# A change to a kernel

A Trainium2 kernel in raw Bass. Each change is traced through the code before it is run; then its result is given, and at the end why.

## The inputs

From the reference program:

~~~python
D_MODEL = 1024
BATCH = 1
SEQ = 512
DEPTH = 2
N_MIXERS = 2
N_NSA_LAYERS = (DEPTH + 1) // 2
N_HGRN_LAYERS = DEPTH // 2
NSA_HEADS = 16
NSA_KV_GROUPS = 4
NSA_GROUP_SIZE = NSA_HEADS // NSA_KV_GROUPS
NSA_HEAD_DIM = D_MODEL // NSA_HEADS
NSA_Q_DIM = NSA_HEADS * NSA_HEAD_DIM
NSA_KV_DIM = NSA_KV_GROUPS * NSA_HEAD_DIM
NSA_IN_DIM = NSA_Q_DIM + 6 * NSA_KV_DIM + 3 * NSA_HEADS
CMP_BLOCK = 32
CMP_STRIDE = 16
SEL_BLOCK = 64
N_SELECT = 8
WINDOW = 512
Q_BLOCK = 32
FORCED_SCORE = 1.0e4
REL_BUCKETS = 32
REL_MAX_DISTANCE = 1024
HGRN_EXPAND = 128
HGRN_HEADS = D_MODEL // HGRN_EXPAND
HGRN_KEY_DIM = HGRN_EXPAND
HGRN_VALUE_DIM = D_MODEL // HGRN_HEADS
HGRN_F_DIM = HGRN_HEADS * HGRN_KEY_DIM
HGRN_IN_DIM = 2 * HGRN_F_DIM + 2 * D_MODEL
HGRN_CHUNK = 32
MOE_GROUPS = 4
MOE_EXPERTS_PER_GROUP = 4
MOE_EXPERTS = MOE_GROUPS * MOE_EXPERTS_PER_GROUP
MOE_TOP_K = 2
MOE_FF = 512
MOE_ROW_BLOCK = 128
NORM_EPS = 1e-6
HEAD_DIM = 64
D_FF = 2752
A_HEADS = 6
A_WIDTH = 384
def setup_inputs(seed=0):
    out = dict(first_inputs(seed))
    for name, value in second_inputs(seed + 1).items():
        if name != "x":
            out[name + "_2"] = value
    return out
def setup_inputs(seed=0):
    import zlib
    import numpy as np
    out = dict(_drawn_inputs(seed))
    spreads = {}
    factors = {'norm_g': 3.33,
     'nsa_q_gain': 8.0,
     'nsa_k_gain': 8.0,
     'nsa_cmp_pe': 6.578,
     'hgrn_lower_bounds': 7.655,
     'hgrn_out_gain': 6.9,
     'ffn1_norm_2': 3.292,
     'rwkv_a0_2': 2.866,
     'rwkv_k_k_2': 8.0,
     'rwkv_k_a_2': 4.81,
     'rwkv_ln_w_2': 5.805,
     'rwkv_ln_b_2': 8.0,
     'rwkv_vres_mu_2': 44.427,
     'rwkv_v0_2': 67.989,
     'dsa_kv_norm_2': 8.0,
     'ffn2_norm_2': 4.671,
     'final_norm_2': 22.117}
    for name, (base, spread) in spreads.items():
        noise = np.random.default_rng([zlib.crc32(name.encode()), seed]).standard_normal(out[name].shape)
        drawn = base * np.exp(spread * noise) if base else spread * noise
        out[name] = jnp.asarray(drawn.astype(out[name].dtype))
    for name, factor in factors.items():
        out[name] = (out[name] * factor).astype(out[name].dtype)
    return out
~~~

## The kernel

This version passes the check below. Parts that the changes do not touch are left out, as marked.

~~~python
from contextlib import ExitStack
from itertools import chain
import numpy as np
import concourse.bass as bass
from concourse import mybir
ALU = mybir.AluOpType
ACT = mybir.ActivationFunctionType
F32 = mybir.dt.float32
F32R = mybir.dt.float32r
I32 = mybir.dt.int32
AX = mybir.AxisListType.X
NEG = -1.0e30
# ... lines 13 to 15 left out
SLOT = 4096
ARENA = 26240
# ... lines 18 to 23 stand in the diff
         ("vmu", 1), ("w0", 6), ("a0", 6), ("lora", 768), ("kk", 6), ("ka", 6), ("rk", 6), ("lnw", 6),
# ... lines 25 to 49 left out
    def mark(self, *key):
        self.n += self.step
        if key:
            self.table[key] = self.n
        return self.sem, self.step
    def also(self, *key):
        self.table[key] = self.n
    def at(self, *key):
        return self.sem, self.table[key] if self.final else 0
# ... lines 59 to 61 left out
    def wait_ge(self, sem, value):
        if value > self.known.get(id(sem), 0):
            self.known[id(sem)] = value
            self.e.wait_ge(sem, value)
    def chain(self):
        self.wait_ge(self.sem, self.n)
class Count:
    def op(self, *args, **kw):
        return self
    then_inc = wait_ge = dma_start = indirect_dma_start = matmul = transpose = activation = op
# ... lines 72 to 81 left out
    def take(self, key, *ends):
        i = self.n % len(self.bufs)
        self.n += 1
        self.place[key], self.before_it[key], self.ends[i] = i, self.ends[i], ends
        return self.bufs[i]
    def buf(self, key):
        return self.bufs[self.place.get(key, 0)]
    def before(self, key):
        return [signal.at(*event) for signal, *event in self.before_it[key]]
# ... lines 91 to 93 left out
def by_halves(x):
    return x.rearrange("p (a b) -> p b a", a=2)
def by_pairs(x):
    return x.rearrange("p (b a) -> p a b", a=2)
def in_halves(x):
    return x.rearrange("p (a b) -> p a b", a=2)
# ... lines 100 to 110 left out
def build(nc, T, out):
    ctx = ExitStack()
    with ctx:
# ... lines 114 to 117 left out
        def both(name, n):
            with nc.sbuf_tensor(name, [128, n], F32) as a:
                pass
            return a, sb(name + "_r", [128, n], F32R)
        slot_bufs = [sb(f"slot{i}", [128, SLOT])[:, :] for i in range(NSLOT)]
        xT = sb("xT", [128, 8, 512])
        hflat, hflat_r = both("hT", 4096)
# ... lines 125 to 129 left out
        modv = sb("modv", [128, 4, 24])
# ... lines 131 to 134 left out
        arena, arena_r = both("arena", ARENA)
        psum = [ctx.enter_context(nc.psum_tensor(f"ps{i}", [128, 512], F32)) for i in range(8)]
        rdram = nc.dram_tensor("rdram", (16, 640), F32).ap()
        skew = nc.dram_tensor("skew", (16, 128 * 641), F32).ap()
        hrow = nc.dram_tensor("hrow", (512, 1024), F32).ap()
        yrow = [nc.dram_tensor(f"yrow{i}", (NB * 128, 1024), F32).ap() for i in range(2)]
        pe, act, dve, pool = (Engine(sem(f"{n}_done")) for n in ("pe", "act", "dve", "pool"))
        sp = Engine(sem("sp_none"))
        weights_in = [Signal(sem(f"weights_in{i}"), 16) for i in range(NSLOT + 5)]
        consts_in, x_in, inputs_in = (Signal(sem(n), 16) for n in ("consts_in", "x_in", "inputs_in"))
# ... lines 145 to 149 left out
        rows_out = [Signal(sem(f"rows_out{i}"), 16) for i in range(2)]
        combined = [Signal(sem(f"combined{i}"), 16) for i in range(8)]
# ... lines 152 to 167 left out
            def take(self, key, *ends):
                return all_banks.take((self.stage, key), *ends)
            def buf(self, key):
                return all_banks.buf((self.stage, key))
            def before(self, key):
                return all_banks.before((self.stage, key))
# ... lines 174 to 183 left out
            def r(self, *shape):
                self.at += -self.at % 64
                return self.f(*shape, of=arena_r)
            def f(self, *shape, of=arena):
                n = int(np.prod(shape))
                assert self.at + n <= self.end, (self.at, n, self.end)
                ap = of[:, self.at:self.at + n]
                self.at += n
                if len(shape) == 2:
                    ap = ap.rearrange("p (a b) -> p a b", a=shape[0])
                if len(shape) == 3:
                    ap = ap.rearrange("p (a b c) -> p a b c", a=shape[0], b=shape[1])
                return ap
# ... lines 197 to 199 left out
        def cn(name):
            o, w = COFF[name]
            return const[:, o:o + w]
        ident, ones, blk = cn("ident"), cn("ones"), cn("blk")
# ... lines 204 to 262 left out
        def lin3_pe(p, c, ps, pieces, name, count, rh, rl, end, kt=8, ready=None, first=0, stacked=False):
# ... lines 264 to 305 left out
        def tok3_pe(p, c, ps, pieces, name, width, rh, rl, end, ready=None):
# ... lines 307 to 324 left out
        def busy_pe(p, bank, count):
            for _ in range(count):
                p.matmul(bank, ident, const[:, 0:bank.shape[-1]], start=True, stop=True, skip_group_check=True)
# ... lines 328 to 339 left out
        def rms_act(a, name, ps, m, dst, bias=None, split=False):
# ... lines 341 to 476 left out
        early, late = adas[0:4], adas[4:]
# ... lines 478 to 533 left out
        ar = Arena()
        Rb = ar.f(16, 512)
        pre.slices = [(arena[:, 4096 + i * SLOT:4096 + (i + 1) * SLOT], weights_in[NSLOT + i]) for i in range(4)]
        ar = Arena(20480)
        pre.sq, pre.rs, pre.tmp = [ar.f(512), ar.f(512)], ar.f(512), [ar.f(512), ar.f(512)]
# ... lines 539 to 541 left out
        pre.ps = Banks("pre")
# ... lines 543 to 637 left out
        ar = Arena()
        ar.at = 8192
        nsa.hl = Arena().r(8, 512)
        nsa.q = ar.f(8, 512)
        nsa.ks, nsa.kw = ar.f(2, 512), ar.f(2, 512)
# ... lines 643 to 648 left out
        mark = ar.at
# ... lines 650 to 654 left out
        nsa.ps = Banks("nsa")
# ... lines 656 to 851 left out
        ar.at = mark
        att = Stage("att")
        att.scores = ring([ar.f(2, 512) for _ in range(4)])
        att.turned = ring([ar.f(2, 512) for _ in range(3)])
# ... lines 856 to 858 left out
        att.ps = banks(0, 1, 2, 3, 4, 5)
        att.ada = banks(6)
        att.out = banks(7)
        att.lo = arena_r[:, 8192:12288].rearrange("p (k t) -> p k t", k=8)
# ... lines 863 to 981 left out
        def att_dve(v, cuts):
# ... lines 983 to 1022 left out
            def scale(u):
# ... lines 1024 to 1106 left out
        def res_dve(v, m, gate, moe):
            edge(dve, m.name)
            route_early_dve(v, moe)
            for i in range(8):
# ... lines 1111 to 1116 left out
                v.scalar_tensor_tensor(out=in_halves(xT[:, i, :]), in0=by_pairs(m.ps.buf((m.name, "out", i))),
                                       scalar=gate[:, i:i + 1],
                                       in1=in_halves(xT[:, i, :]), op0=ALU.mult, op1=ALU.add).then_inc(*dve.mark(m.name, "out", i))
        def moe_plan(l, resid):
# ... lines 1121 to 1127 left out
            m.first, m.second = banks(3), banks(4)
# ... lines 1129 to 1131 left out
            m.ext = [ar.f(SLOT) for _ in range(4)]
            m.rows = by4(m.ext[2])
            m.lg = ar.f(4, 20)
            m.root, m.rs, m.warm = ar.f(4), ar.f(4), ar.f(1)
# ... lines 1136 to 1142 stand in the diff
            m.row_end = lambda t4, hf: (act if t4 else dve).at(m.name, "row", t4, hf)
# ... lines 1144 to 1152 left out
            m.Lt = arena_r[:, ar.at:ar.at + 1024].rearrange("p (a b) -> p a b", a=8)
            assert ar.at + 1024 <= 5 * 4096
            m.xg = [ar.f(1024) for _ in range(2)]
            m.xh, m.xl = ([hflat_r[:, o:o + 1024] for o in (h, 2048 + h)] for h in (0, 1024))
            m.gsb = [ar.f(512) for _ in range(2)]
            m.spare = arena[:, ar.at:ar.at + 512]
# ... lines 1159 to 1164 stand in the diff
            m.steps = [[(t - 1, part, j) for part in range(2) for j in range(4) if 0 <= t - 1 < NB]
# ... lines 1166 to 1168 left out
            m.w = ring(list(zip(slot_bufs + m.ext[0:3], weights_in)))
            m.ps = Banks(m.name)
            m.yd = yrow[l]
            m.l = l
            return m
        def moe_sp(s, m):
# ... lines 1175 to 1200 left out
            for eng in (pe, act, dve):
                sp.wait_ge(*eng.at(n, "cuts used"))
# ... lines 1203 to 1260 left out
        def moe_pe(p, m):
# ... lines 1262 to 1303 left out
            pe.wait_ge(*dve.at(n, "first block"))
# ... lines 1305 to 1339 left out
            def up(b):
                xh, xl = m.xh[b % 2], m.xl[b % 2]
                for side, end in ((0, (act, n, "silu", b)), (1, (dve, n, "gated", b))):
# ... lines 1343 to 1345 left out
                    for j in range(4):
# ... lines 1347 to 1351 left out
                        for u in range(2):
                            k, cs = 2 * j + u, slice(u * 512, u * 512 + 512)
                            ks = slice(k * 128, k * 128 + 128)
                            p.matmul(bank, xh[:, ks], by_halves(hi[:, cs]), start=k == 0, stop=False, skip_group_check=True)
                            p.matmul(bank, xl[:, ks], by_halves(hi[:, cs]), start=False, stop=False, skip_group_check=True)
                            t = p.matmul(bank, xh[:, ks], by_halves(lo[:, cs]), start=False, stop=k == 7, skip_group_check=True)
# ... lines 1358 to 1364 stand in the diff
                pe.wait_ge(*dve.at(n, "a lo", b))
                for k in range(4):
# ... lines 1367 to 1370 left out
                    ks = slice(k * 128, k * 128 + 128)
                    for hf in range(2):
                        cs = slice(hf * 512, hf * 512 + 512)
                        p.matmul(bank[hf], ah[:, ks], by_halves(hi[:, cs]), start=k == 0, stop=False, skip_group_check=True)
                        p.matmul(bank[hf], al[:, ks], by_halves(hi[:, cs]), start=False, stop=False, skip_group_check=True)
# ... lines 1376 to 1385 stand in the diff
                    up(t - 1)
                if t == 1:
# ... lines 1388 to 1407 stand in the diff
            n = m.name
# ... lines 1409 to 1412 left out
        def route_tile_act(a, m, k):
            n = m.name
            act.wait_ge(*m.resid(k))
            a.activation(m.h[:, k, :], xT[:, k, :], ACT.Identity, scale=Acol[:, m.j, k:k + 1]).then_inc(*act.mark(n, "h", k))
            if k > 1:
                act.wait_ge(*pool.at(n, "sum", k - 2))
            a.activation(m.sq[k % 2], xT[:, k, :], ACT.Square).then_inc(*act.mark(n, "sq", k))
# ... lines 1420 to 1431 left out
        def moe_act(a, m, norm=None, cuts=None):
# ... lines 1433 to 1442 left out
            act.wait_ge(*pe.at(n, "cuts used"))
# ... lines 1444 to 1446 left out
            act.wait_ge(*dve.at(n, "second less first"))
            a.activation(m.w2, m.d, ACT.Exp).then_inc(*act.mark(n, "second exp"))
            act.wait_ge(*dve.at(n, "factor"))
            for t4 in range(1, 4):
                for hf in range(2):
                    act.wait_ge(*pe.at(n, "row", t4, hf))
                    a.activation(m.rows[:, t4, hf * 512:hf * 512 + 512], m.rps.buf((t4, hf)), ACT.Copy,
                                 scale=m.rs[:, t4:t4 + 1]).then_inc(*act.mark(n, "row", t4, hf))
            def turned(b, hf):
                return ps.buf(("x", b, hf)) if b else (m.first if hf else m.second).buf(("x", hf))
            def x_hi(b):
                if b > 1:
                    act.wait_ge(*pe.at(n, "used", b - 2, 1, 3))
# ... lines 1460 to 1468 left out
            def silu(b):
                if b > 1:
                    act.wait_ge(*pe.at(n, "a turned", b - 2))
                act.wait_ge(*pe.at(n, "used", b, 0, 3))
                a.activation(m.gsb[b % 2], ps.buf(("up", b, 0)), ACT.Silu).then_inc(*act.mark(n, "silu", b))
            def y(b):
                act.wait_ge(*pe.at(n, "y", b))
                if b > 1:
                    act.wait_ge(*rows_out[b % 2].at(n, b - 2))
                for hf in range(2):
                    a.activation(m.ysb[b % 2][:, hf * 512:hf * 512 + 512], ps.buf(("y", b, hf)), ACT.Copy) \
                        .then_inc(*act.mark(n, "y", b, hf))
# ... lines 1481 to 1486 stand in the diff
                for i in range(len(m.steps[t])):
# ... lines 1488 to 1498 stand in the diff
                    if i == 9 and t == NB:
# ... lines 1500 to 1516 stand in the diff
                for dt in range(8):
                    norm_act(a, norm, dt)
        def route_early_dve(v, m):
            n = m.name
            shift = modv[:, m.j, 0:8]
            v.tensor_tensor(m.shifts, m.router, shift.unsqueeze(2).to_broadcast([128, 8, 20]), ALU.mult).then_inc(*dve.mark())
            v.tensor_tensor(m.diag, ident.unsqueeze(1).to_broadcast([128, 8, 128]),
                            shift.unsqueeze(2).to_broadcast([128, 8, 128]), ALU.mult).then_inc(*dve.mark(n, "shift diagonal"))
        def moe_dve(v, m, norm=None, cuts=None):
# ... lines 1526 to 1529 left out
            def tt(o, x, y, op, *key):
                dve.chain()
                v.tensor_tensor(o, x, y, op).then_inc(*dve.mark(*key))
            def ts(o, x, s1, s2, op0, op1, *key):
# ... lines 1534 to 1538 left out
            def stt(o, x, s1, y, op0, op1, *key):
                dve.chain()
                v.scalar_tensor_tensor(out=o, in0=x, scalar=s1, in1=y, op0=op0, op1=op1).then_inc(*dve.mark(*key))
# ... lines 1542 to 1583 left out
            for hf in range(2):
                hs = slice(hf * 512, hf * 512 + 512)
                dve.wait_ge(*act.at(n, "shift row", hf))
                dve.wait_ge(*pe.at(n, "row", 0, hf))
                v.scalar_tensor_tensor(out=m.rows[:, 0, hs], in0=m.rps.buf((0, hf)), scalar=m.rs[:, 0:1],
                                       in1=m.shift_row[:, hs], op0=ALU.mult, op1=ALU.add).then_inc(*dve.mark(n, "row", 0, hf))
            bank = m.second.buf("ranks")
            dve.wait_ge(*pe.at(n, "ranks"))
            rank, iota = bank[:, 0:64].rearrange("p (a e) -> p a e", a=4), cn("iota")
# ... lines 1593 to 1599 left out
            v.tensor_tensor_scan(m.end, ones[:, 0:16], m.nb, 0.0, ALU.mult, ALU.add).then_inc(*dve.mark())
# ... lines 1601 to 1615 left out
            for jj in range(2):
                tt(m.Rt[:, 4 * jj:4 * jj + 4, :], m.Rt[:, 4 * jj:4 * jj + 4, :].bitcast(F32),
                   cn("tid").unsqueeze(2).to_broadcast([128, 4, NB + 1]), ALU.mult)
            tt(m.Lt, iota.unsqueeze(1).to_broadcast([128, 8, 128]), m.lo.unsqueeze(2).to_broadcast([128, 8, 128]), ALU.is_equal,
# ... lines 1620 to 1623 left out
            tt(m.cmpb, iota[:, 0:nx].unsqueeze(2).to_broadcast([128, nx, 16]), m.end.unsqueeze(1).to_broadcast([128, nx, 16]),
               ALU.is_ge)
            reduce(m.ebf, m.cmpb, ALU.add)
# ... lines 1627 to 1632 stand in the diff
                reduce(m.sg, m.ex, ALU.add)
                invert(m.sg)
                dve.wait_ge(*act.at(n, "second exp"))
                ts(m.d, m.w2, 1.0, None, ALU.add, None)
                invert(m.d)
                tt(m.w1, m.d, m.sg, ALU.mult)
                tt(m.w2, m.w2, m.w1, ALU.mult, n, "mix weights")
            def turned(b, hf):
                return ps.buf(("x", b, hf)) if b else (m.first if hf else m.second).buf(("x", hf))
            def x_lo(b):
                for hf in range(2):
                    hs = slice(hf * 512, hf * 512 + 512)
                    dve.wait_ge(*act.at(n, "x hi", b, hf))
                    v.tensor_tensor(m.xl[b % 2][:, hs], turned(b, hf), m.xh[b % 2][:, hs].bitcast(F32),
                                    ALU.subtract).then_inc(*dve.mark(n, "x lo", b, hf))
# ... lines 1648 to 1651 left out
            def gated(b):
                dve.wait_ge(*act.at(n, "silu", b))
                dve.wait_ge(*pe.at(n, "used", b, 1, 3))
                v.tensor_tensor(m.gsb[b % 2], m.gsb[b % 2], ps.buf(("up", b, 1)), ALU.mult) \
                    .then_inc(*dve.mark(n, "gated", b))
            for t in range(NB + 2):
# ... lines 1658 to 1661 left out
                for i in range(len(m.steps[t])):
# ... lines 1663 to 1671 left out
                    if i == 7 and t == 1:
# ... lines 1673 to 1705 stand in the diff
        def moe_pool(g, m):
# ... lines 1707 to 1709 left out
            for b in range(1, NB):
                if b > 2:
                    pool.wait_ge(*pe.at(n, "x turned", b - 2, 1))
# ... lines 1713 to 1727 stand in the diff
        ar = Arena()
# ... lines 1729 to 1732 left out
        ar = Arena(4 * 4096)
        hg.R0, hg.rows = ar.f(2, 8, 128), ar.f(2, 8, 128)
        hg.spans = Arena(5 * 4096).r(1024)
        ar = Arena(5 * 4096 + 1024)
        hg.places = ar.f(320)
        hg.after, hg.diag1 = hg.places[:, 0:128], hg.places[:, 288:320]
# ... lines 1739 to 1743 left out
        ar = Arena(ARENA - 4096)
        hg.hi, hg.kx = [ar.r(4, 128) for _ in range(2)], [ar.f(512) for _ in range(2)]
        hg.AT, hg.ke, hg.sq, hg.St = ar.f(512), ar.f(384), ar.f(512), [ar.f(128) for _ in range(3)]
        hg.X = [hflat[:, i * 2048:i * 2048 + 2048] for i in range(2)]
        hg.cuts = Cuts("hgrn", [rows_job(T["hgrn"][i], 512) for i in range(4)]
                       + [tiles_job(T["hgrn"][4 + i]) for i in range(4)])
        hg.ps = Banks("hgrn")
# ... lines 1751 to 1771 left out
        def hg_sums_pe(p, m):
# ... lines 1773 to 1784 stand in the diff
            pe.wait_ge(*act.at("hgrn", "x rows"))
            for t4 in range(4):
# ... lines 1787 to 1808 stand in the diff
            v.tensor_tensor(hg.lb, sm("hl0"), sm("hl1"), ALU.max).then_inc(*dve.mark())
            dve.chain()
            v.tensor_tensor(hg.t1, sm("hl0"), hg.lb, ALU.subtract).then_inc(*dve.mark())
            v.tensor_tensor(hg.t2, sm("hl1"), hg.lb, ALU.subtract).then_inc(*dve.mark("hgrn", "bound less top"))
# ... lines 1813 to 1820 left out
            v.tensor_tensor(hg.oml, hg.t1, hg.oml, ALU.mult).then_inc(*dve.mark("hgrn", "bounds"))
        def hg_proj_pe(p):
# ... lines 1823 to 1829 left out
            p.matmul(bank, ones, m.gsb[0], start=True, stop=True, skip_group_check=True).then_inc(*pe.mark("hgrn", "factor"))
# ... lines 1831 to 1836 left out
            for b in range(2):
                for hf in range(2):
# ... lines 1839 to 1842 left out
                    for h in range(4):
                        t = p.matmul(bank[:, h * 128:h * 128 + 128], hg.R0[:, b, 4 * hf + h, :], ident, start=True, stop=True,
# ... lines 1845 to 1850 left out
            lin3_pe(p, hg.cuts, hg.ps, pieces, ("hgrn", "proj"), 16, hTr, hg.hl, lambda i: (act, "hgrn", "proj", i))
# ... lines 1852 to 1858 stand in the diff
                .then_inc(*act.mark("hgrn", "root"))
            for k in range(8):
                act.wait_ge(*dve.at("hgrn", "whole", k))
                a.activation(hTr[:, k, :], hg_tmp(k), ACT.Identity,
                             bias=modv[:, 2, k:k + 1]).then_inc(*act.mark("hgrn", "x hi", k))
# ... lines 1864 to 1867 left out
            for s_ in range(4):
                hs = slice(4 * (s_ % 2), 4 * (s_ % 2) + 4)
# ... lines 1870 to 1880 left out
                for t4 in range(4):
                    if s_ < 2:
                        bank = by4(hg.ps.buf(("hgrn", "f", s_, t4)))
                        act.wait_ge(*pe.at("hgrn", "f", s_))
                        a.activation(chunk_of(hg.L, hs, t4), bank, ACT.Sigmoid).then_inc(*act.mark())
# ... lines 1886 to 1898 left out
                if s_ > 1:
                    act.wait_ge(*dve.at("hgrn", "f", s_ - 2))
                    a.activation(hg.L[:, hs, :], hg.L[:, hs, :], ACT.Ln).then_inc(*act.mark("hgrn", "log", s_ - 2))
# ... lines 1902 to 1910 left out
        def hg_proj_dve(v):
# ... lines 1912 to 1916 left out
            v.tensor_tensor(by4(m.gsb[0]), ident.unsqueeze(1).to_broadcast([128, 4, 128]),
                            hg.rs.unsqueeze(2).to_broadcast([128, 4, 128]), ALU.mult).then_inc(*dve.mark("hgrn", "factor diagonal"))
# ... lines 1919 to 1933 left out
            for s_ in range(4):
                hs = slice(4 * (s_ % 2), 4 * (s_ % 2) + 4)
                for i in range((1, 3, 0, 0)[s_], 8):
                    cut_lo(v, c, 8 * s_ + i + 3)
                if s_ < 2:
                    for t4 in range(4):
# ... lines 1940 to 1944 left out
                        v.tensor_tensor(x, x, hg.rows[:, 1, hs, :], ALU.mult).then_inc(*dve.mark())
                        v.tensor_tensor(k, k, hg.rows[:, 1, hs, :], ALU.mult).then_inc(*dve.mark())
                        dve.chain()
                        v.tensor_tensor(x, x, hg.rows[:, 0, hs, :], ALU.add).then_inc(*dve.mark("hgrn", "f", s_))
# ... lines 1949 to 1953 left out
                        v.tensor_copy(hg.v[:, hs, t4, :], by4(hg.ps.buf(("hgrn", "v", s_ - 2, t4)))) \
# ... lines 1955 to 1959 left out
        def hg_scan_pe(p):
# ... lines 1961 to 2089 left out
            for s, (t, half) in enumerate(hg.parts):
# ... lines 2091 to 2107 left out
                for k in range(4 * half, 4 * half + 4):
                    ks = slice(k % 4 * 128, k % 4 * 128 + 128)
# ... lines 2110 to 2123 left out
        def hg_scan_act(a):
# ... lines 2125 to 2170 left out
            def roots(g):
                hs = slice(16 * g, 16 * g + 16)
# ... lines 2173 to 2183 left out
            def y_hi(h):
                act.wait_ge(*dve.at("hgrn", "y", h))
                a.activation(hg.Lr[:, h, :], hg.q[:, h, :], ACT.Copy).then_inc(*act.mark("hgrn", "y hi", h))
# ... lines 2187 to 2235 left out
        def hg_scan_dve(v):
# ... lines 2237 to 2276 left out
                v.tensor_copy(hg.St[0], bank[:, 0:128]).then_inc(*dve.mark("hgrn", "S", h, 0))
# ... lines 2278 to 2285 left out
                v.tensor_copy(hg.ss[:, 4 * h:4 * h + 4], hg.misc.buf(("sums", h))[:, 0:4]).then_inc(*dve.mark("hgrn", "sums", h))
            def factors(g):
                hs = slice(16 * g, 16 * g + 16)
                dve.wait_ge(*act.at("hgrn", "roots", g))
                v.reciprocal(hg.ss[:, hs], hg.ss[:, hs]).then_inc(*dve.mark("hgrn", "factors", g))
            def y(h):
                dve.wait_ge(*pool.at("hgrn", "gated", h))
                dve.wait_ge(*pe.at("hgrn", "spread", h))
                v.scalar_tensor_tensor(out=hg.q[:, h, :], in0=hg.q[:, h, :], scalar=sm("out_gain"),
                                       in1=hg.misc.buf(("spread", h)), op0=ALU.mult, op1=ALU.mult) \
                    .then_inc(*dve.mark("hgrn", "y", h))
            def y_lo(h):
                dve.wait_ge(*act.at("hgrn", "y hi", h))
                v.tensor_tensor(hg.ktr[:, h, :], hg.q[:, h, :], hg.Lr[:, h, :].bitcast(F32), ALU.subtract) \
                    .then_inc(*dve.mark("hgrn", "y lo", h))
# ... lines 2301 to 2359 left out
                g.tensor_tensor(k, k, hg.ke, ALU.mult).then_inc(*pool.mark("hgrn", "ke", h))
# ... lines 2361 to 2368 left out
                g.tensor_tensor(hg.q[:, h, :], hg.q[:, h, :], hg.g[:, h, :], ALU.mult).then_inc(*pool.mark("hgrn", "gated", h))
# ... lines 2370 to 2515 left out
        def mix_plan(l):
# ... lines 2517 to 2560 left out
            early, late = slot_bufs[1], slot_bufs[0]
# ... lines 2562 to 2640 left out
        def mix_proj_pe(p, m):
# ... lines 2642 to 2646 left out
            for s, i in enumerate(m.order):
# ... lines 2648 to 2667 left out
                elif s == 11:
# ... lines 2669 to 2672 left out
                    for t4 in range(4):
                        ts = slice(t4 * 128, t4 * 128 + 128)
# ... lines 2675 to 2681 left out
        def mix_proj_act(a, m):
            n, c = m.name, m.cuts
            side = index_act(a, m)
            for s in range(len(m.order) + 2):
                first, second = mix_cuts(m, s)
                for i in first:
                    cut_hi(a, c, i)
                if 0 < s <= len(m.order):
                    i = m.order[s - 1]
                    if i is None:
                        for t4 in range(4):
                            act.wait_ge(*pe.at(n, "tok"))
                            a.activation(m.rv[:, t4, :], m.ps.buf((n, "tok", t4))[:, 0:256], ACT.Identity,
                                         scale=rs_col[:, t4:t4 + 1]).then_inc(*act.mark(n, "tok", t4))
# ... lines 2696 to 2735 left out
        def mix_proj_dve(v, m):
# ... lines 2737 to 2767 left out
            for s in range(len(m.order) + 3):
                first, second = mix_cuts(m, s)
# ... lines 2770 to 2942 left out
        def index_act(a, m):
            n = m.name
            u = 0
            for qt in range(1, 4):
                w = (qt + 1) * 128
                for h in range(8):
# ... lines 2949 to 2953 left out
                    a.activation(m.rel[u % 2][:, 0:w], m.ps.buf(("index", qt, h))[:, 0:w], ACT.Relu,
                                 scale=0.125 * 8 ** -0.5).then_inc(*act.mark(n, "relu", qt, h))
# ... lines 2956 to 3123 left out
            def take(key, *end):
                bank = ps.take(key, *end)
                for e in ps.before(key):
                    pe.wait_ge(*e)
                return bank
# ... lines 3129 to 3234 left out
            def tt(o, x, y, op, *key):
                dve.chain()
                v.tensor_tensor(o, x, y, op).then_inc(*dve.mark(*key))
# ... lines 3238 to 3307 left out
            def take(what, end):
                bank = [m.cps.take((what, i, r), end(r)) for r in range(2)]
                for r in range(2):
                    for e in m.cps.before((what, i, r)):
                        pe.wait_ge(*e)
                return bank
# ... lines 3314 to 3436 left out
            def take(key, *end):
                bank = ps.take(key, *end)
                for e in ps.before(key):
                    pe.wait_ge(*e)
                return bank
# ... lines 3442 to 3533 left out
        PARTS = [(j, ks, t) for j in range(2) for ks in ((4, 5, 6, 7), (3, 0, 1, 2)) for t in range(4)]
# ... lines 3535 to 3703 left out
        fin.ps = Banks("fin")
# ... lines 3705 to 3935 left out
    m1 = _rows(a["moe_w1"]).reshape(32, 1, 128, 4096)
    m3 = _rows(a["moe_w3"]).reshape(32, 1, 128, 4096)
    m2 = _rows(a["moe_w2"]).reshape(32, 1, 128, 4096)
# ... lines 3939 to 4009 left out
~~~

## The check

Each version is built for the chip and then run in the instruction-level simulator with its race detector on. The run must end, and the outputs must be finite and agree with the reference within bounds. A version can fail by a data race, a semaphore race, a deadlock, NaN or inf, wrong values, a read of memory that it has not written, or a refusal by the build. The simulator fills memory that was never written with NaN and refuses most reads of bytes that still belong to an earlier tile.

## Change 1, to the kernel above

~~~diff
--- before.py
+++ after.py
@@ -18,6 +18,8 @@
 AEND = ARENA - 2048
 NB = 23
 NE = 16
+TAIL = 2
+NG = NB - TAIL
 SMALL = [("c", 8), ("ada_b", 96), ("norm_g", 32), ("q_gain", 1), ("k_gain", 3), ("pe_k", 32), ("pe_v", 32),
          ("w2k", 128), ("w2v", 128), ("hl0", 8), ("hl1", 8), ("out_gain", 1),
          ("router", 2 * 160), ("f1n", 16), ("mixn", 16), ("f2n", 16), ("finn", 8), ("mu", 20),
@@ -1136,7 +1138,10 @@
             m.mx, m.ex, m.sg, m.oh = ar.f(4), ar.f(4, 4), ar.f(4), ar.f(4, 4)
             m.el, m.eq, m.count, m.fresh = ar.f(4, 4), ar.f(4, 4), ar.f(16), ar.f(16)
             m.o1, m.o2, m.prod = ar.f(4, 4), ar.f(4, 4), ar.f(4, 16)
-            m.m1, m.m2, m.w1, m.w2, m.d = ar.f(4), ar.f(4), ar.f(4), ar.f(4), ar.f(4)
+            m.m1, m.m2, m.w12, m.d = ar.f(4), ar.f(4), ar.f(8), ar.f(4)
+            m.w1, m.w2, m.kept = m.w12[:, 0:4], m.w12[:, 4:8], ar.f(8)
+            m.late, m.lo1, m.late_lo, m.late_w = ar.f(TAIL, 8), ar.f(8), ar.f(TAIL, 8), ar.f(TAIL, 8)
+            m.spot_lo, m.spot_w, m.share = ar.f(TAIL, 4), ar.f(TAIL, 4), ar.f(TAIL)
             m.H, m.pk = ar.f(2, 64), ar.f(2, 64)
             m.in_blocks, m.in_first = ar.f(8), ar.f(4)
             m.M16, m.nb, m.end, m.jump = ar.f(64), ar.f(16), ar.f(16), ar.f(16)
@@ -1159,6 +1164,13 @@
             assert ar.at + 512 <= 5 * 4096 + 1024
             m.ah, m.al = [ar.r(512) for _ in range(2)], [ar.r(512) for _ in range(2)]
             m.ysb = [ar.f(1024) for _ in range(2)]
+            m.spot_r = [ar.r(512) for _ in range(TAIL)]
+            m.spot = m.xg[(NB - 2) % 2].rearrange("p (a b) -> p a b", a=4 * TAIL)
+            m.picked = [m.ext[2][:, i * 1024:i * 1024 + 1024] for i in range(4)] + m.xg \
+                + [hflat[:, o:o + 1024] for o in (1024, 3072)]
+            m.sums = [m.ext[0][:, i * 1024:i * 1024 + 1024] for i in range(4)]
+            m.yh, m.yl = ([arena_r[:, o + i * 1024:o + i * 1024 + 1024] for i in range(TAIL)]
+                          for o in (SLOT, SLOT + 2048))
             cut_r = [arena_r[:, 3 * SLOT:3 * SLOT + 2048], arena_r[:, 3 * SLOT + 2048:4 * SLOT],
                      wbuf_r[:, 0:2048], wbuf_r[:, 2048:4096]]
             m.pairs = ring([(x[:, 0:1024], x[:, 1024:2048]) for x in cut_r])
@@ -1358,7 +1370,7 @@
                         t.then_inc(*pe.mark(n, "used", b, side, j))
             def down(b):
                 ah, al = m.ah[b % 2], m.al[b % 2]
-                bank = [ps.take(("y", b, hf), (act, n, "y", b, hf)) for hf in range(2)]
+                bank = [ps.take(("y", b, hf), (act, n, "y", b, hf) if b < NG else (dve, n, "y lo", b)) for hf in range(2)]
                 for hf in range(2):
                     for e in ps.before(("y", b, hf)):
                         pe.wait_ge(*e)
@@ -1376,10 +1388,34 @@
                         t = p.matmul(bank[hf], ah[:, ks], by_halves(lo[:, cs]), start=False, stop=k == 3, skip_group_check=True)
                     t.then_inc(*pe.mark(n, "used", b, 2, k))
                 pe.also(n, "y", b)
+            def turn_spots():
+                bank = [ps.take(("spot", i), (act, n, "spot", i)) for i in range(TAIL)] + [ps.take("share", (act, n, "share"))]
+                pe.wait_ge(*pool.at(n, "spots"))
+                for i in range(TAIL):
+                    for e in ps.before(("spot", i)):
+                        pe.wait_ge(*e)
+                    for t4 in range(4):
+                        t = p.transpose(bank[i][:, t4 * 128:t4 * 128 + 128], m.spot[:, 4 * i + t4, :], ident)
+                    t.then_inc(*pe.mark(n, "spot turned", i))
+                for e in ps.before("share"):
+                    pe.wait_ge(*e)
+                for i in range(TAIL):
+                    for t4 in range(4):
+                        t = p.matmul(bank[TAIL][:, i:i + 1], m.spot[:, 4 * i + t4, :], m.spot_w[:, i, t4:t4 + 1],
+                                     start=i == 0 and t4 == 0, stop=t4 == 3, skip_group_check=True)
+                t.then_inc(*pe.mark(n, "share"))
+            def put(bank, i, dt, first):
+                ks = slice(dt * 128, dt * 128 + 128)
+                pe.wait_ge(*dve.at(n, "y lo", NG + i))
+                p.matmul(bank, m.yh[i][:, ks], by_halves(m.spot_r[i]), start=first, stop=False, skip_group_check=True)
+                return p.matmul(bank, m.yl[i][:, ks], by_halves(m.spot_r[i]), start=False, stop=i == TAIL - 1,
+                                skip_group_check=True)
             index()
             for t in range(NB + 2):
                 if 1 < t < NB:
                     turn_x(t)
+                if t == NB:
+                    turn_spots()
                 if 1 <= t - 2 < NB - 1:
                     turn_a(t - 2)
                 if 0 <= t - 1 < NB:
@@ -1388,20 +1424,21 @@
                     turn_x(1)
                 if 0 <= t - 2:
                     down(t - 2)
-            out = [[ps.take(("out", hf, i), (dve, n, "out" if hf else "half", 2 * i + 1)) for i in range(4)] for hf in range(2)]
-            for hf in range(2):
-                for i in range(4):
-                    for e in ps.before(("out", hf, i)):
+            out = [ps.take(("out", dt), (dve, n, "out", dt)) for dt in range(8)]
+            for dt in range(6):
+                for e in ps.before(("out", dt)):
+                    pe.wait_ge(*e)
+                put(out[dt], 0, dt, True)
+            for dt in range(8):
+                if dt > 5:
+                    for e in ps.before(("out", dt)):
                         pe.wait_ge(*e)
-            busy_pe(p, out[0][0], 12)
-            for t4 in range(4):
-                pe.wait_ge(*dve.at(n, "mixed", t4))
-                for dt in range(8):
-                    o = dt % 2 * 256 + t4 % 2 * 128
-                    p.transpose(out[t4 // 2][dt // 2][:, o:o + 128], m.ext[t4][:, dt * 128:dt * 128 + 128], ident) \
-                        .then_inc(*pe.mark(n, "turned", t4, dt))
-                if t4 < 3:
-                    busy_pe(p, out[1][3][:, 384:512], 4)
+                    put(out[dt], 0, dt, True)
+                for t4 in range(4):
+                    pe.wait_ge(*dve.at(n, "mixed", t4))
+                    p.matmul(out[dt][:, t4 * 128:t4 * 128 + 128], m.sums[t4][:, dt * 128:dt * 128 + 128], ident, start=False,
+                             stop=False, is_transpose=True, skip_group_check=True)
+                put(out[dt], 1, dt, False).then_inc(*pe.mark(n, "turned", dt))
             if m.l == 0:
                 hg_sums_pe(p, m)
         def route_early_act(a, m):
@@ -1481,6 +1518,25 @@
             def y_out(b):
                 act.wait_ge(*act.at(n, "y", b, 1))
                 a.dma_start(m.yd[b * 128:b * 128 + 128, :], m.ysb[b % 2]).then_inc(*rows_out[b % 2].mark(n, b))
+            def spots():
+                for i in range(TAIL):
+                    act.wait_ge(*pe.at(n, "spot turned", i))
+                    a.activation(in_halves(m.spot_r[i]), by_pairs(ps.buf(("spot", i))), ACT.Copy) \
+                        .then_inc(*act.mark(n, "spot", i))
+                act.wait_ge(*pe.at(n, "share"))
+                a.activation(m.share, ps.buf("share")[:, 0:TAIL], ACT.Copy).then_inc(*act.mark(n, "share"))
+            def y_hi(b):
+                act.wait_ge(*pe.at(n, "y", b))
+                act.wait_ge(*dve.at(n, "lo", NB - 1, 2, 3))
+                act.wait_ge(*act.at(n, "share"))
+                for hf in range(2):
+                    a.activation(m.yh[b - NG][:, hf * 512:hf * 512 + 512], ps.buf(("y", b, hf)), ACT.Copy,
+                                 scale=m.share[:, b - NG:b - NG + 1]).then_inc(*act.mark(n, "y hi", b, hf))
+            def weighted(t4):
+                y0 = m.picked[2 * t4]
+                act.wait_ge(*pool.at(n, "kept"))
+                act.wait_ge(*combined[2 * t4].at(n))
+                a.activation(y0, y0, ACT.Copy, scale=m.kept[:, t4:t4 + 1]).then_inc(*act.mark(n, "weighted", t4))
             for t in range(NB + 2):
                 if t == 0:
                     x_hi(0)
@@ -1488,11 +1544,13 @@
                     piece = next(ahead, None)
                     if piece is not None:
                         moe_hi(a, m, piece)
-                    if i == 0 and t > 2:
+                    if i == 0 and 2 < t < NG + 3:
                         y(t - 3)
                     if i == (6 if t == 1 else 1) and t < NB:
                         x_hi(t)
-                    if i == 2 and t > 2:
+                    if i == 1 and t == NB:
+                        spots()
+                    if i == (1 if t == NG + 2 else 2) and 2 < t < NG + 3:
                         y_out(t - 3)
                     if i == 2 and 1 < t <= NB:
                         a_hi(t - 2)
@@ -1500,17 +1558,14 @@
                         a_hi(t - 1)
                     if i == 4 and 0 < t <= NB:
                         silu(t - 1)
-            y(NB - 1)
-            y_out(NB - 1)
+            y_hi(NG)
+            for t4 in range(4):
+                weighted(t4)
+            y_hi(NB - 1)
             for i in range(4 if m.l else 3):
                 cut_hi(a, cuts, i)
             if m.l == 0:
                 hg_bounds_act(a)
-            act.wait_ge(*dve.at(n, "mix weights"))
-            for t4 in range(4):
-                y0 = m.ext[t4][:, 0:1024]
-                act.wait_ge(*combined[2 * t4].at(n))
-                a.activation(y0, y0, ACT.Copy, scale=m.w1[:, t4:t4 + 1]).then_inc(*act.mark(n, "weighted", t4))
             if m.l == 0:
                 hg_squares_act(a, m)
             if norm is not None:
@@ -1627,6 +1682,7 @@
             ts(m.ebf, m.ebf, NE - 1.0, None, ALU.min, None)
             copy(m.ebi, m.ebf, n, "experts")
             def mix_weights():
+                stt(m.in_blocks, m.hi, NG - 0.5, m.in_blocks, ALU.is_lt, ALU.mult)
                 ts(m.in_blocks, m.in_blocks, 128.0, None, ALU.mult, None)
                 copy(m.slot_i, m.in_blocks)
                 dve.wait_ge(*act.at(n, "group exp"))
@@ -1673,33 +1729,37 @@
                         gated(0)
                     if i == 8 and t <= NB:
                         gated(t - 1)
-            mix_weights()
+                    if i == 10 and t == 2:
+                        mix_weights()
+            def y_lo(b):
+                for hf in range(2):
+                    hs = slice(hf * 512, hf * 512 + 512)
+                    dve.wait_ge(*act.at(n, "y hi", b, hf))
+                    v.scalar_tensor_tensor(out=m.yl[b - NG][:, hs], in0=ps.buf(("y", b, hf)), scalar=m.share[:, b - NG:b - NG + 1],
+                                           in1=m.yh[b - NG][:, hs].bitcast(F32), op0=ALU.mult, op1=ALU.subtract) \
+                        .then_inc(*dve.mark(n, "y lo", b))
+            def mixed(t4):
+                y0, y1 = m.picked[2 * t4:2 * t4 + 2]
+                dve.wait_ge(*act.at(n, "weighted", t4))
+                dve.wait_ge(*combined[2 * t4 + 1].at(n))
+                v.scalar_tensor_tensor(out=m.sums[t4], in0=y1, scalar=m.kept[:, 4 + t4:5 + t4], in1=y0, op0=ALU.mult, op1=ALU.add) \
+                    .then_inc(*dve.mark(n, "mixed", t4))
+            def onto(dt):
+                dve.wait_ge(*pe.at(n, "turned", dt))
+                v.scalar_tensor_tensor(out=xT[:, dt, :], in0=ps.buf(("out", dt)), scalar=modv[:, m.j, 16 + dt:17 + dt],
+                                       in1=xT[:, dt, :], op0=ALU.mult, op1=ALU.add).then_inc(*dve.mark(n, "out", dt))
+            y_lo(NG)
+            for t4 in range(4):
+                mixed(t4)
+            y_lo(NB - 1)
             for i in range(4 if m.l else 3):
                 cut_lo(v, cuts, i)
             if m.l == 0:
                 hg_bounds_dve(v)
-            def mixed(t4):
-                y0, y1 = m.ext[t4][:, 0:1024], m.ext[t4][:, 1024:2048]
-                dve.wait_ge(*act.at(n, "weighted", t4))
-                dve.wait_ge(*combined[2 * t4 + 1].at(n))
-                v.scalar_tensor_tensor(out=y0, in0=y1, scalar=m.w2[:, t4:t4 + 1], in1=y0, op0=ALU.mult, op1=ALU.add) \
-                    .then_inc(*dve.mark(n, "mixed", t4))
-            def onto(hf, dt):
-                ts = slice(256 * hf, 256 * hf + 256)
-                dve.wait_ge(*pe.at(n, "turned", 2 * hf + 1, dt | 1))
-                v.scalar_tensor_tensor(out=xT[:, dt, ts], in0=ps.buf(("out", hf, dt // 2))[:, dt % 2 * 256:dt % 2 * 256 + 256],
-                                       scalar=modv[:, m.j, 16 + dt:17 + dt], in1=xT[:, dt, ts], op0=ALU.mult, op1=ALU.add) \
-                    .then_inc(*dve.mark(n, "out" if hf else "half", dt))
-            mixed(0)
-            mixed(1)
             for dt in range(8):
-                onto(0, dt)
-            mixed(2)
-            mixed(3)
-            for dt in range(8):
+                onto(dt)
                 if norm is not None and dt > 1:
                     norm_dve(v, norm, dt - 2)
-                onto(1, dt)
             if norm is not None:
                 norm_dve(v, norm, 6)
                 norm_dve(v, norm, 7)
@@ -1713,15 +1773,41 @@
                 g.indirect_dma_start(m.xg[b % 2], None, hrow,
                                      bass.IndirectOffsetOnAxis(ap=m.idx[:, b:b + 1], axis=0)) \
                     .then_inc(*gathered[b % 2].mark(n, b))
-            pool.wait_ge(*dve.at(n, "mix weights"))
-            pool.wait_ge(*pe.at(n, "y", NB - 1))
+            spots_pool(g, m)
             for i in range(2):
-                pool.wait_ge(*rows_out[i].at(n, NB - 1 - (NB - 1 - i) % 2))
+                pool.wait_ge(*rows_out[i].at(n, NG - 1 - (NG - 1 - i) % 2))
+            pool.wait_ge(*pe.at(n, "x turned", NB - 1, 1))
+            pool.wait_ge(*pe.at(n, "share"))
+            pool.wait_ge(*pe.at(n, "used", NG, 1, 3))
+            pool.wait_ge(*dve.at(n, "lo", NG - 1, 2, 3))
             for i in range(8):
                 jj, t4 = i % 2, i // 2
-                g.indirect_dma_start(m.ext[t4][:, jj * 1024:jj * 1024 + 1024], None, m.yd,
+                g.indirect_dma_start(m.picked[i], None, m.yd,
                                      bass.IndirectOffsetOnAxis(ap=m.sl_i[jj][:, t4:t4 + 1], axis=0)) \
                     .then_inc(*combined[i].mark(n))
+        def spots_pool(g, m):
+            n, iota = m.name, cn("iota")
+            def both(x):
+                return x.unsqueeze(1).to_broadcast([128, TAIL, 8])
+            def tt(o, x, y, op, *key):
+                pool.chain()
+                g.tensor_tensor(o, x, y, op).then_inc(*pool.mark(*key))
+            pool.wait_ge(*dve.at(n, "mix weights"))
+            for i in range(TAIL):
+                g.tensor_scalar(m.late[:, i, :], m.hi, float(NG + i), None, ALU.is_equal).then_inc(*pool.mark())
+            g.tensor_scalar(m.lo1, m.lo, 1.0, None, ALU.add).then_inc(*pool.mark())
+            g.tensor_scalar(m.kept, m.hi, NG - 0.5, None, ALU.is_lt).then_inc(*pool.mark())
+            tt(m.late_lo, m.late, both(m.lo1), ALU.mult)
+            tt(m.late_w, m.late, both(m.w12), ALU.mult)
+            tt(m.kept, m.kept, m.w12, ALU.mult, n, "kept")
+            tt(m.spot_lo, m.late_lo[:, :, 0:4], m.late_lo[:, :, 4:8], ALU.add)
+            tt(m.spot_w, m.late_w[:, :, 0:4], m.late_w[:, :, 4:8], ALU.add)
+            pool.chain()
+            g.tensor_scalar(m.spot_lo, m.spot_lo, 1.0, None, ALU.subtract).then_inc(*pool.mark())
+            pool.wait_ge(*pe.at(n, "x turned", NB - 2, 1))
+            for i in range(TAIL):
+                tt(m.spot[:, 4 * i:4 * i + 4, :], iota.unsqueeze(1).to_broadcast([128, 4, 128]),
+                   m.spot_lo[:, i, :].unsqueeze(2).to_broadcast([128, 4, 128]), ALU.is_equal, n, "spots")
         hg = Stage("hgrn")
         hg.hl = Arena(ARENA - 4096).r(8, 512)
         hg.root, hg.rs = tiny[:, 44:48], tiny[:, 48:52]
@@ -1773,12 +1859,11 @@
             bank = hg.ps.take("rows", (act, "hgrn", "x rows"))
             for e in hg.ps.before("rows"):
                 pe.wait_ge(*e)
-            for hf, ts in enumerate((slice(0, 256), slice(256, 512))):
-                for k in range(8):
-                    c = k % 4 * 32
-                    pe.wait_ge(*act.at("hgrn", "x sq", k, hf))
-                    p.matmul(bank[c:c + 32, ts], ones[:, 0:32], hg_sq(m, k, hf), start=k < 4, stop=k > 3,
-                             skip_group_check=True).then_inc(*pe.mark("hgrn", "x sums", k, hf))
+            for k in range(8):
+                c = k % 4 * 32
+                pe.wait_ge(*act.at("hgrn", "x sq", k))
+                p.matmul(bank[c:c + 32, :], ones[:, 0:32], hg_sq(m, k), start=k < 4, stop=k > 3,
+                         skip_group_check=True).then_inc(*pe.mark("hgrn", "x sums", k))
             bank = hg.ps.take("sums", (act, "hgrn", "root"))
             for e in hg.ps.before("sums"):
                 pe.wait_ge(*e)
@@ -1787,22 +1872,20 @@
                 t = p.matmul(bank[:, t4:t4 + 1], m.gsb[1][:, t4 * 128:t4 * 128 + 128], corners, start=True, stop=True,
                              skip_group_check=True)
             t.then_inc(*pe.mark("hgrn", "x col"))
-        def hg_sq(m, k, hf):
-            o = k % 2 * 512 + hf * 256
-            return m.xg[k // 2 % 2][:, o:o + 256]
+        def hg_sq(m, k):
+            o = k % 2 * 512
+            return m.xg[k // 2 % 2][:, o:o + 512]
         def hg_bounds_act(a):
             act.wait_ge(*dve.at("hgrn", "bound less top"))
             a.activation(hg.t1, hg.t1, ACT.Exp).then_inc(*act.mark())
             a.activation(hg.t2, hg.t2, ACT.Exp).then_inc(*act.mark("hgrn", "bound exp"))
             a.activation(hg.root, eps[:, 0:1].to_broadcast([128, 4]), ACT.Sqrt).then_inc(*act.mark())
         def hg_squares_act(a, m):
-            for hf, done in enumerate(("half", "out")):
-                for k in range(8):
-                    if k > 3:
-                        act.wait_ge(*pe.at("hgrn", "x sums", k - 4, hf))
-                    act.wait_ge(*dve.at(m.name, done, k))
-                    a.activation(hg_sq(m, k, hf), xT[:, k, hf * 256:hf * 256 + 256], ACT.Square) \
-                        .then_inc(*act.mark("hgrn", "x sq", k, hf))
+            for k in range(8):
+                if k > 3:
+                    act.wait_ge(*pe.at("hgrn", "x sums", k - 4))
+                act.wait_ge(*dve.at(m.name, "out", k))
+                a.activation(hg_sq(m, k), xT[:, k, :], ACT.Square).then_inc(*act.mark("hgrn", "x sq", k))
         def hg_tmp(k):
             return moes[0].spare if k % 2 else moes[0].gsb[1]
         def hg_bounds_dve(v):
@@ -1852,7 +1935,7 @@
             edge(pe, "hgrn scan")
         def hg_proj_act(a):
             c, m = hg.cuts, moes[0]
-            act.wait_ge(*pe.at("hgrn", "x sums", 7, 1))
+            act.wait_ge(*pe.at("hgrn", "x sums", 7))
             a.activation(m.gsb[1], hg.ps.buf("rows"), ACT.Copy).then_inc(*act.mark("hgrn", "x rows"))
             act.wait_ge(*pe.at("hgrn", "x col"))
             a.activation(hg.root, hg.ps.buf("sums")[:, 0:4], ACT.Sqrt, scale=1.0 / 1024, bias=eps) \
~~~

### Trace

1. Inventory, in diff order.
- `TAIL = 2`, `NG = 21`, with `NB = 23`.
- `moe_plan`: small tiles `m.w12`, `m.kept`, `m.late`, `m.lo1`, `m.late_lo`, `m.late_w`, `m.spot_lo`, `m.spot_w`, `m.share`; then `m.spot_r` (1024 floats), and aliases `m.spot` (on `m.xg[1]`), `m.picked` (`ext[2]`, `xg`, two `hflat` pieces), `m.sums` (`ext[0]`), `m.yh`/`m.yl` (`ext[1]`).
- `moe_pe`: ends of the "y" banks for b = 21, 22; `turn_spots`; `put`; eight "out" banks with a transpose between the `put` pairs.
- `moe_act`: `spots`, `y_hi`, `weighted`; `y`/`y_out` stop at block 20.
- `moe_dve`: a mask on `in_blocks`; `mix_weights` moves to t == 2; `y_lo`, `mixed`, `onto`.
- `moe_pool`: `spots_pool`, changed waits, gathers into `m.picked`.
- `hg_*`: halves become whole 512 columns; `"x sq"` and `"x sums"` lose their hf key.

2. Arena space. The printed assert `ar.at + 512 <= 5 * 4096 + 1024` puts the end of `m.gsb` at 20992 or lower. `ah`/`al` add 2048, `ysb` 2048 and `spot_r` 1024, so the end is at most 26112 of 26240. The line with the default end of `Arena` is left out, but against `ARENA` this fits.

3. `mix_weights` at i == 10, t == 2: does that step exist? `m.steps[2]` has 8 entries from block 1; the entries of block 0's third matrix are in left-out lines, and four of them give 12. Its inputs "group exp" and "second exp" come from ACT before its block loop. No cycle shows.

4. Values. Slots with `m.hi` of 21 or 22 get `in_blocks` 0, hence row 0 of `m.yd`, which block 0 writes, and `m.kept` makes the weight 0. `spot_lo` is lo+1 summed over two choices, minus 1. One block serves one expert, so at most one choice lies in a tail block; no choice gives -1, which matches no iota. The share matmul is spot.T @ weight, one value per slot, and column 1 finds its bits clear after the single start. `in_halves(spot_r) <- by_pairs` stores token 2b+a at a*256+b, and `by_halves` reads it back in token order. These agree.

5. PSUM ring over the end, numbering eight banks from `turn_spots`: spot0=0, spot1=1, share=2, a21=3, up22=4,5, y21=6,7. A turn of block 22 must follow (its call is left out), =0; y22=1,2; out0..out5=3,4,5,6,7,0; out6,out7=1,2. out3 and out4 wait for `"y lo"` 21, which `put(…, 0, …)` needs as well; out6 and out7 wait for `"y lo"` 22 and are handled under `if dt > 5`. DVE reaches `y_lo(NB - 1)` after the four `mixed`, none of which waits for out banks. No deadlock. `"y lo"` is marked twice, and the table keeps the later value.

6. Accumulating transpose. Is `start=False, is_transpose=True` legal and additive for fp32? The Trainium skill's PSUM page says only that 1- and 2-byte transposes never accumulate; for fp32 adding it does not say. This remains a doubt about values.

7. `m.spot` on `m.xg[1]`. Block 21 is the last odd gather; `pool.wait_ge(*pe.at(n, "x turned", NB - 2, 1))` covers its readers. The later gather into xg[1] waits for "share", after PE's reads of the spots; the one into xg[0] waits for `"x turned", NB - 1, 1`. Closed.

8. `ext` reuse. With two slots (NSLOT's line is left out; `slot_bufs[0]` and `[1]` appear), the ring has five places. Loads by step: up(b) uses 3b-1 and 3b, down(b) for 1 ≤ b ≤ 21 uses 3b+4. down(20)=64 is on ext[2], down(21)=67 on ext[0], down(22)=68 on ext[1]. The gather into ext[2] waits for `dve "lo", NG - 1, 2, 3`; `y_hi` waits for `"lo", NB - 1, 2, 3` before it writes ext[1]; `mixed` follows `y_lo(NG)` and so that same wait, covering ext[0]. These waits match.

9. `hflat` reuse. `m.xh, m.xl = ([hflat_r[:, o:o + 1024] for o in (h, 2048 + h)] for h in (0, 1024))`. For h = 0, xh is at 0 and 2048; for h = 1024, xl[0] is 1024:2048 and xl[1] is 3072:4096. `m.picked[6]` is `hflat[:, 1024:2048]` = xl[0]; `m.picked[7]` is `hflat[:, 3072:4096]` = xl[1]. `up(b)` uses `m.xl[b % 2]`, so block 21 uses xl[1] and block 22 uses xl[0]. `pool.wait_ge(*pe.at(n, "used", NG, 1, 3))` is the end of up(21), which frees xl[1]. Who frees xl[0]?

10. The pool waits before gather 6, one by one:
- rows_out[0] to block 20, rows_out[1] to block 19: ACT's `y_out(20)`, from down(20) at t = 22.
- "x turned" 22, 1: PE at t = 22.
- "share": PE at t = 23, inside `turn_spots()`, before `up(22)` in the same trip.
- "used" 21, 1, 3: t = 22.
- dve "lo" 20, 2, 3: weights of down(20), t = 22.
The write of xl[0] by `x_lo(22)` is covered, because the share bank is the former second x22 bank and PE waits for its end. The reads are not: `p.matmul(bank, xl[:, ks], by_halves(hi[:, cs]), …)` of up(22), 8 k steps on each side, come after "share" on PE. Nothing in Pool's list reaches `"used"` 22, 1, 3.

11. Could gathers 0 to 5 hold back gather 6? They only increment `combined[i]`, and Pool waits for none of them. The DMA page of the Trainium skill says that DMAs through the same engine are not ordered, and only a completion semaphore orders. The removed `pool.wait_ge(*pe.at(n, "y", NB - 1))` used to cover every up read; it is gone. So the indirect DMA into hflat[:, 1024:2048] and PE's reads of xl[0] in block 22 are unordered. The finding is a write against a read of the same SBUF bytes.

12. Remaining places. The hgrn squares write `m.xg` after "out" k; that follows "turned", which waits for all four `mixed`, so gathered rows in xg are read before. `hg_sq` is 512 wide at offset 0 or 512 of a 1024 tile: in range. k and k-4 share a place and k > 3 waits for "x sums" k-4. The keys in `hg_proj_act` match.

13. Weighing. The fp32 accumulating transpose is a possible value fault, but it comes at the end of the stage. The unordered pair on hflat[:, 1024:2048] is in every schedule, since no semaphore links gather 6 to the end of up(22), and it is met earlier. The forecast is a data race reported on that SBUF range.

Verdict before the run: it fails with a data race (chance of passing: 6 in 100).

### Result

The version was refused by the build.

~~~text
AssertionError: tensor_tensor on nc.gpsimd: is_equal with in0 dt.float32, in1 dt.float32 and out dt.float32 has no Pool-engine datapath: with a floating-point out the Pool engine runs only pow, or add, subtract and mult on floating-point inputs (neuron-cc: NCC_IBIR766 "the Pool engine only supports pow/add/subtract/mult for float TensorTensor", or NCC_IXCG966 / NCC_IXCG083 when in0 is a 32- or 64-bit integer); use nc.vector.tensor_tensor
  line 3880, in pool_program: moe_pool(g, moes[0])
  line 1776, in moe_pool: spots_pool(g, m)
  line 1809, in spots_pool: tt(m.spot[:, 4 * i:4 * i + 4, :], iota.unsqueeze(1).to_broadcast([128, 4, 128]),
  line 1794, in tt: g.tensor_tensor(o, x, y, op).then_inc(*pool.mark(*key))
~~~

## Trying a fix

The build refuses a float32 `tensor_tensor` with `is_equal` on `nc.gpsimd`: with a floating-point output, Pool has only pow, add, subtract and mult for that form. The call is the added `tt(m.spot[:, 4 * i:4 * i + 4, :], ...)` in `spots_pool`. The preceding Pool products and sums passed, as did `tensor_scalar` with `is_equal` into `m.late`. A repair must give 1 where iota equals `m.spot_lo` and 0 elsewhere. Subtracting, then comparing with 0.0 by `tensor_scalar`, does so exactly on small integers and stays on Pool; using DVE would need new waits around `m.xg`. The refusal also hid the fault of steps 9 to 11: gather 6 overwrites `xl[0]` without a wait for `up(22)`, so it needs `"used", NB - 1, 1, 3`.

~~~diff
--- before.py
+++ after.py
@@ -1783,4 +1783,6 @@
             for i in range(8):
                 jj, t4 = i % 2, i // 2
+                if i == 6:
+                    pool.wait_ge(*pe.at(n, "used", NB - 1, 1, 3))
                 g.indirect_dma_start(m.picked[i], None, m.yd,
                                      bass.IndirectOffsetOnAxis(ap=m.sl_i[jj][:, t4:t4 + 1], axis=0)) \
@@ -1807,6 +1809,9 @@
             pool.wait_ge(*pe.at(n, "x turned", NB - 2, 1))
             for i in range(TAIL):
-                tt(m.spot[:, 4 * i:4 * i + 4, :], iota.unsqueeze(1).to_broadcast([128, 4, 128]),
-                   m.spot_lo[:, i, :].unsqueeze(2).to_broadcast([128, 4, 128]), ALU.is_equal, n, "spots")
+                spot = m.spot[:, 4 * i:4 * i + 4, :]
+                tt(spot, iota.unsqueeze(1).to_broadcast([128, 4, 128]),
+                   m.spot_lo[:, i, :].unsqueeze(2).to_broadcast([128, 4, 128]), ALU.subtract)
+                pool.chain()
+                g.tensor_scalar(spot, spot, 0.0, None, ALU.is_equal).then_inc(*pool.mark(n, "spots"))
         hg = Stage("hgrn")
         hg.hl = Arena(ARENA - 4096).r(8, 512)
~~~

Subtract is among the operations the message allows, and `tensor_scalar` with `is_equal` was already accepted. `pool.chain()` orders the pair, and `"spots"` marks the comparison, so PE sees finished tiles. The wait before gather 6 follows both sides of `up(22)`, which need no combined gather, so no cycle arises. The remaining risks are the fp32 accumulating transpose, the mixed group in one PSUM bank, and buffer reuse by the next stage in left-out lines. A pass is somewhat more likely than not. Chance of passing: 62 in 100.

The patched version passed the check.

The pass confirms that subtract followed by a comparison with 0.0 builds on Pool and gives values within bounds. The patch removes the refused instruction and keeps the masks on Pool. The wait before gather 6 was not tested alone; no run reported the race, which is read from the printed code. It also holds back gather 7, which needs only block 21's reads. The patched version was not run on a chip.

## Why change 1 failed

The rule is the one in the message: a `tensor_tensor` on Pool with a floating-point output may be pow, or add, subtract or mult on floating-point inputs, but not a comparison. The other `tt` calls of `spots_pool` keep to `ALU.mult` and `ALU.add`.

The second fault has its own rule: a DMA may overwrite a tile that another engine reads only after a wait that reaches that engine's last read of it. The removed `pool.wait_ge(*pe.at(n, "y", NB - 1))` gave that.

On a chip. The build refuses this version, so no program exists and nothing reaches a chip.

The trace in hindsight. No step tested the new Pool instructions for legality. Step 1 lists `spots_pool` by name, step 4 takes its mask as computable, and step 7 checks `m.spot` for who else uses `m.xg[1]`. The assumption was that a comparison legal as `g.tensor_scalar(..., ALU.is_equal)`, or on DVE as `tt(m.Lt, ..., ALU.is_equal`, is legal as `g.tensor_tensor` too.

Step 13 ranked the race as the first thing met, but a refusal by the build precedes any simulated race. The deciding steps 9, 10 and 11 hold on recount against the printed code: `m.xl` starts at 1024 and 3072, and the Pool waits reach "used" 21, 1, 3 but not "used" 22, 1, 3.

Step 6 left the accumulating fp32 transpose as a doubt. That line is unchanged in the patched version, so the check accepts it; this says nothing about the chip.

To carry over. When a change moves mask building to Pool, check each new `g.tensor_tensor` by its operation and dtypes: a comparison of two tensors into a floating-point output is refused there, though a subtract followed by `is_equal` with 0.0 in `g.tensor_scalar` builds.
